# A change to a kernel

A Trainium2 kernel in raw Bass. Each change is traced through the code before it is run; then its result is given, and at the end why.

## The inputs

From the reference program:

~~~python
D_MODEL = 1024
BATCH = 1
SEQ = 512
DEPTH = 1
GRID_W = 64
CTX_LEN = 256
N_MIX_GROUPS = 4
D_GROUP = D_MODEL // N_MIX_GROUPS
D_MIX = N_MIX_GROUPS * D_GROUP
A_HEADS = 4
A_QK = 32
A_V = D_GROUP // A_HEADS
Q_BLOCK = 128
ROPE_BASE = 10000.0
B_HEADS = 4
B_DIM = D_GROUP // B_HEADS
WIN_R = 8
WIN_C = 16
POOL_SIZES = (2, 4, 8, 16)
POOL_CH = D_GROUP // len(POOL_SIZES)
HY_CH = D_GROUP
HY_ORDER = 2
HY_SHORT = 3
HY_BANDS = 16
HY_EMB = 1 + 2 * HY_BANDS
HY_HIDDEN = 64
HY_SIN_FREQ = 1.0
HY_MIN_DECAY = math.log(1e-2) / 1.5
HY_MAX_DECAY = math.log(1e-2) / 0.3
D_IN = 2 * A_HEADS * 2 * A_QK + A_HEADS * A_V + 3 * B_HEADS * B_DIM + D_GROUP + (HY_ORDER + 1) * HY_CH
N_EXPERTS = 16
N_EXPERT_GROUPS = 4
TOPK_GROUPS = 1
TOP_K = 2
D_EXPERT = 512
EPS = 1e-6
F32 = jnp.float32
DEPTH_2 = 2
N_META = 16
BLOCK = 128
META_PAD = BLOCK - N_META
RMS_EPS = 1e-6
NEG_INF = -1e30
LRU_WIDTH = D_MODEL // 2
LRU_HEADS = 8
LRU_BLOCK_W = LRU_WIDTH // LRU_HEADS
CONV_W = 4
LRU_C = 8.0
def setup_inputs(seed=0):
    out = dict(first_inputs(seed))
    for name, value in second_inputs(seed + 1).items():
        if name != "x":
            out[name + "_2"] = value
    return out
def setup_inputs(seed=0):
    import zlib
    import numpy as np
    out = dict(_drawn_inputs(seed))
    spreads = {}
    factors = {'a_lambda': 8.0,
     'b_rpb': 8.0,
     'mix_norm_ab_2': 3.708,
     'lru_b_a_2': 44.077,
     'lru_b_i_2': 32.54,
     'q_norm_2': 8.0,
     'k_norm_2': 8.0,
     'attn_sinks_2': 200.0,
     'mix_norm_ret_2': 75.863,
     'lru_conv_b_2': 4.927,
     'ffn_norm_2': 8.0}
    for name, (base, spread) in spreads.items():
        noise = np.random.default_rng([zlib.crc32(name.encode()), seed]).standard_normal(out[name].shape)
        drawn = base * np.exp(spread * noise) if base else spread * noise
        out[name] = jnp.asarray(drawn.astype(out[name].dtype))
    for name, factor in factors.items():
        out[name] = (out[name] * factor).astype(out[name].dtype)
    return out
~~~

## The kernel

This version passes the check below. Parts that the changes do not touch are left out, as marked.

~~~python
import math
from contextlib import ExitStack
import concourse.bass as bass
from concourse import mybir
ALU = mybir.AluOpType
ACT = mybir.ActivationFunctionType
AX_X = mybir.AxisListType.X
F32 = mybir.dt.float32
U32 = mybir.dt.uint32
I32 = mybir.dt.int32
P = 128
D = 1024
KT = D // P
S = 512
C = 256
META = 16
T2 = META + S
HALF2 = T2 // 2
NKEY = C + S
ST = S // P
NKT = NKEY // P
GRID = 64
WIN_R, WIN_C = 8, 16
HEADS = 4
# ... lines 25 to 39 left out
STREAM = [
    ("mod1", 16),
# ... lines 42 to 65 left out
CONST = [("ident", 128), ("ones", 128), ("head_ones", 128), ("swap_a", 128), ("swap_q", 128),
# ... lines 67 to 76 left out
    def __init__(self, banks, order, after, released, order_step=0, free_step=0):
        self.bank, self.banks, self.order, self.after, self.released = banks[0], banks, order, after, released
        self.order_step, self.free_step = order_step, free_step
class Banks:
# ... lines 81 to 86 left out
        after = sorted({self.last[b] for b in banks if self.last[b] is not None})
# ... lines 88 to 94 left out
    def many(self, n, banks=tuple(range(8))):
        out = []
        for _ in range(n):
            out.append(self.take(banks[self.turn % len(banks)]))
            self.turn += 1
        return out
    def loop_on(self, pattern, turns):
        out = [self.take(bank) for bank in pattern]
        for p in out:
            p.order_step, p.free_step = len(pattern), pattern.count(p.bank)
        self.order += len(pattern) * (turns - 1)
        for bank in set(pattern):
            self.releases[bank] += (turns - 1) * pattern.count(bank)
            self.last[bank] = (bank, self.releases[bank])
        return out
    def settle(self):
        waits = sorted({x for x in self.last if x is not None})
        self.last = [(b, self.releases[b]) if self.releases[b] else None for b in range(8)]
        self.turn = 0
        return waits
    def own_banks(self):
        assert all(self.last[b] == (b, self.releases[b]) for b in range(8))
    def loop(self, n, turns, banks):
        assert n % len(banks) == 0
        out = [self.take(banks[i % len(banks)]) for i in range(n)]
        for p in out:
            p.order_step, p.free_step = n, n // len(banks)
        self.order += n * (turns - 1)
        for b in banks:
            self.releases[b] += (turns - 1) * (n // len(banks))
            self.last[b] = (b, self.releases[b])
        self.turn = 0
        return out
def seven_banks(pair):
    a, b, c = (3 * (pair % 2) + i for i in range(3))
    return [b, a, b, c, b, c, b]
P1, P2, P6, P5, P7, P3, P4 = range(7)
FF_PAIRS, FF_LOOPED, FF_BODY = FFT - 1, 12, 6
FF_HALF = FFT // 2
def rows_of_pair(seven, odd):
    return (seven[P7], seven[P4]) if odd else (seven[P2], seven[P3])
def sevens(products):
    return [products[i:i + 7] for i in range(0, len(products), 7)]
def plan():
    b = Banks()
# ... lines 140 to 148 stand in the diff
        r["hy_t", o] = b.many(4)
        r["hy_f", o] = b.many(4)
        r["hy_i", o] = b.many(2)
    for name, n in (("aq", 2), ("ak", 4), ("rope", 4), ("bq", 2), ("bk", 4), ("pool", 2), ("v", NKT),
                    ("pool_w", 2)):
        r[name] = b.many(n)
    def scores(s, kind):
        if s < len(STEPS):
            r["scores", s, kind] = b.take(0, 1, 2) if kind == "A" else b.take(3, 4)
    def turned(s, kind):
        r["T", s, kind] = [b.take(5), b.take(6)]
    def weighed(s, kind):
        if s >= 0:
            r["PV", s, kind] = b.take(6)
    scores(0, "A")
    scores(0, "B")
    for s in range(len(STEPS)):
        scores(s + 1, "A")
        turned(s, "A")
        weighed(s - 1, "B")
        scores(s + 1, "B")
        turned(s, "B")
        if s % 2 == 1:
            r["out_1", s // 2] = b.take(7)
        weighed(s, "A")
        if s in OUT_AT:
            r["OT", OUT_AT[s]] = [b.take(5), b.take(6)]
    weighed(len(STEPS) - 1, "B")
    r["mod2"] = [b.take(0)]
    r["OT", ST - 1] = [b.take(5), b.take(6)]
    b.turn = 1
    r["w_out"] = b.many(8)
    r["mod2"] += b.many(1)
    r["ms_2"], = b.many(1)
    r["mod2"] += b.many(1)
    r["router"], = b.many(1)
    r["rows"] = b.many(8)
    r["rank"], = b.many(1)
    r["slots"], = b.many(1)
    r["before_jobs"] = b.settle()
    r["moe_out"] = b.many(8)
    r["ms_f"], = b.many(1)
    r["ms_ab"] = b.many(2)
# ... lines 192 to 197 left out
    r["ab_v"] = b.many(5)
# ... lines 199 to 214 left out
    r["ab_out"] = b.many(16)
    for n, halves in ((0, 2), (1, 1)):
# ... lines 217 to 223 left out
        if n == 0:
            r["ms_ret"] = b.many(2)
# ... lines 226 to 258 left out
for _name, _n in (("ms_x", 1), ("ms_c", 1), ("ms_2", 1), ("ms_f", 1), ("ms_ab", 2), ("qk_ms", 5),
# ... lines 260 to 270 left out
def two_blocks(nc, d):
# ... lines 272 to 275 left out
    with ExitStack() as ctx:
# ... lines 277 to 282 left out
        h_flat = sb("normed", KT * NKEY)
# ... lines 284 to 286 left out
        rstd = sb("rstd", T2 + C)
        tiny = sb("tiny", 640)
        arena = sb("arena", 23552)
        ps = ctx.enter_context(nc.psum_tensor("products", [P, 8, 512], F32))
        h1 = h_flat[:, :].rearrange("p (k t) -> p k t", k=KT)
        h2 = h_flat[:, 0:KT * T2].rearrange("p (k t) -> p k t", k=KT)
# ... lines 293 to 308 left out
        ident, ones, head_ones = con("ident"), con("ones"), con("head_ones")
        eps = tiny[:, 0:1]
        silu_c = piece(tiny, 2, KT, 2)
        mod1 = piece(tiny, 18, 16, 2)
# ... lines 313 to 315 left out
        conv_rs = tiny[:, 106:110]
# ... lines 317 to 338 left out
        sq_c = piece(arena, 15352, KT, C)
# ... lines 340 to 342 left out
        sin1, sin2 = h_flat[:, 4736:5248], h_flat[:, 5248:5760]
        ctx_raw = piece(h_flat, 0, KT, C)
        f_in = h_flat[:, 2048:2048 + f_n]
# ... lines 346 to 348 left out
        f_sq = mix[:, :, :].rearrange("p k t -> p (k t)")[:, 0:4096].rearrange(
# ... lines 350 to 353 left out
        spec = piece(arena, 9216, 2, ST, 256)
        prod_t = piece(arena, 14348, 2, 2, 256)
        z1 = piece(arena, 15372, 2, S)
        y_t = piece(arena, 16396, S)
        bias = piece(arena, 17656, HEADS, 15, GRID)
        rope_a = piece(arena, 21496, 2, S)
        pool_inv = piece(arena, 22520, 2, S)
        pool_w = piece(arena, 17400, 2, P)
        aq = piece(arena, 0, 2, S)
        ak = piece(arena, 1024, 2, NKEY)
        bq = piece(arena, 2560, 2, S)
        bk = piece(arena, 3584, 2, NKEY)
        vals = piece(arena, 5120, NKT, 2, 256)
        o_tok = piece(arena, 8192, 2, 2, 256)
        prob_a = piece(arena, 9216, 2, NKEY)
        prob_b = arena[:, 10752:10752 + NKEY]
        prob_t = piece(arena, 12288, 2, NKT, P)
        raw_a = piece(arena, 13824, 4, S)
        o_sq = arena[:, 13824:13824 + 256]
        part_out = [arena[:, a:a + S] for a in [14080 + S * m for m in range(6)] + [21496, 21496 + S]]
        acc2 = piece(h_flat, D, 4, TILE)
        mod_term = h_flat[:, 5 * D:6 * D]
        pool_u = piece(arena, 9216, 2, S + 16)
        pool_s = [piece(arena, 10272 + 1056 * i, 2, S + 16) for i in range(4)]
        pool_y = piece(arena, 9216 + 1056 * 5, 2, S)
        sq_a = piece(arena, 0, KT, T2)
        rows = piece(arena, 0, ST, D)
        job_in = arena[:, 4096:5120]
        job_t = piece(arena, 5120, KT, P)
        silu_t = arena[:, 6144:6656]
        hid = piece(arena, 6656, 4, P)
        job_out = piece(arena, 7168, 2, S)
        got = piece(arena, 8192, 2, ST, D)
        both = piece(arena, 0, ST, D)
        rt = [piece(arena, 16384 + 64 * i, ST, EXPERTS) for i in range(18)]
        place = piece(arena, 17536, 2, ST)
        gate_c = piece(arena, 17552, 2, ST)
        job_e = arena[:, 17568:17568 + JOBS]
        job_i = arena[:, 17600:17600 + JOBS].bitcast(I32)
        n_jobs_i = arena[:, 17632:17633].bitcast(I32)
        slot_hot = piece(arena, 8192, 2 * ST, P)
# ... lines 395 to 400 stand in the diff
        result_now = arena[:, 18182:18183].bitcast(U32)
        token_rows = nc.dram_tensor("token_rows", (S, D), F32, kind="Internal").ap()
        results = nc.dram_tensor("results", (2 * S + P, D), F32, kind="Internal").ap()
        xr = piece(arena, 0, 4, 3 + T2)
        gate = piece(arena, 2124, 4, T2)
        qk = piece(arena, 4236, 5, T2)
        val2 = piece(arena, 6876, 5, P)
        xc = piece(arena, 7516, 4, T2)
        g_r = piece(arena, 9628, 4, T2)
        g_i = piece(arena, 11740, 4, T2)
        g_a = piece(arena, 13852, 4, T2)
        g_m = piece(arena, 15964, 4, T2)
        rope_q = piece(arena, 18076, 2, T2)
        swa_mask = arena[:, 19132:19564]
        qk_sq = piece(arena, 19564, 5, T2)
        qk_rs = piece(arena, 13852, 5, T2)
        rope_t = piece(arena, 16492, 2, T2)
        prob2 = piece(arena, 19564, 2, 4, 272)
        prob2_t = piece(h_flat, 4224, 4, 384)
        act_w = piece(arena, 0, FFT, T2)
        raw_h = [piece(arena, 11616, KT, T2), piece(arena, 14880, KT, S)]
        act_t = [piece(arena, 11616 + 2904 * i, FF_HALF, HALF2) for i in range(3)]
        norm_t = [piece(arena, 20328, 4, HALF2), piece(arena, 21384, 4, HALF2), piece(h_flat, 4224, 4, HALF2)]
        part_w = [piece(arena, 22440, 3, HALF2), piece(h_flat, 5280, 3, HALF2)]
        sums_w = piece(mix[:, :, :].rearrange("p k t -> p (k t)"), 0, 2, 4, 512)
        sums_d = piece(h_flat, 0, 4, FF_HALF * P)
        sq_b = piece(arena, 18976, KT, S)
        ret_y = piece(arena, 0, 16, S)
        ret_q = piece(arena, 8192, 2, S)
        ret_k = piece(arena, 9216, 2, T2)
        ret_v = piece(arena, 10272, 5, S)
        ret_g = piece(arena, 12832, 4, S)
        ret_o = piece(arena, 14880, 4, S)
        ret_sq = piece(arena, 16928, 4, S)
        decay_r = piece(arena, 18976, RET_HEADS, T2)
        rope_r = piece(arena, 21088, 2, T2)
        rot_t = piece(arena, 22144, 2, HALF2)
        mix_flat = mix[:, :, :].rearrange("p k t -> p (k t)")
        ret_s = mix[:, 0:5, 0:S]
        ret_t = [piece(mix_flat, 0, 4, HALF2), piece(h_flat, 4224, 4, HALF2), piece(mix_flat, 1056, 4, HALF2),
                 piece(mix_flat, 2640, 4, HALF2)]
        ret_sums = piece(arena, 14880, 2, 4, 512)
        part_r = [piece(arena, 22672, 3, HALF2), piece(h_flat, 5280, 3, HALF2)]
# ... lines 444 to 449 left out
        done = sem("products_done")
        bank_free = [sem(f"bank_free_{i}") for i in range(8)]
# ... lines 452 to 454 left out
        dft_in, att_in, swa_in, ret_in = (sem(n + "_in") for n in ("dft", "att", "swa", "ret"))
        filter_rest_in = sem("filter_rest_in")
        eps_set = sem("eps_set")
        sin_arg, sin_ready, filter_sq, filter_rs, spec_in = (sem(n) for n in (
            "sin_arg", "sin_ready", "filter_squares", "filter_norms", "spectra_inputs"))
        silu_ready = sem("silu_c_ready")
        squares = sem("squares_ready")
        squares_summed = sem("squares_summed")
        rstd_ready = sem("rstd_ready")
# ... lines 464 to 500 left out
        def bank(p, n=512):
            return ps[:, p.bank, 0:n]
# ... lines 503 to 510 left out
        def ready(eng, p, it=None):
            eng.wait_ge(done, plus(p.order + 1, p.order_step, it))
        def read(eng, p, it=None):
            eng.wait_ge(bank_free[p.bank], plus(p.released, p.free_step, it))
# ... lines 515 to 541 left out
        def _(sp):
            mod1_end = START["mod1"] + 16
# ... lines 544 to 609 left out
        def _(pool):
# ... lines 611 to 617 left out
            for to, name in ((bias, "bias"), (rope_a, "rope_a"), (pool_inv, "pool_inv"), (pool_w, "pool_w")):
                pool.dma_start(to, d[name]).then_inc(att_in, 16)
            ready(pool, r["mod1"])
# ... lines 621 to 637 left out
            def waited(before):
                pool.wait_ge(passed, before)
                pool.tensor_tensor(pool_turn, ones[:, 0:1], ones[:, 0:1], ALU.mult).then_inc(passed, 1)
# ... lines 641 to 679 left out
        def _(pe):
            made = [0]
            tile_no = [0]
            def fill(p, it=None):
                for b, v in p.after:
                    pe.wait_ge(bank_free[b], plus(v, p.free_step, it))
            def finish(p, ins):
                assert p.order == made[0], (p.order, made[0])
                made[0] += 1
                ins.then_inc(done, 1)
# ... lines 690 to 697 left out
            def linear(w, acts, products, pieces, before=None, it=None, tile_first=True):
                kt = w.shape[1]
                for j, (p, (at, n)) in enumerate(zip(products, pieces)):
                    fill(p, it)
                    for k in range(kt):
                        if before is not None and j == 0:
                            before(k)
                        m = pe.matmul(bank(p, n), w[:, k, :], acts[:, k, at:at + n], start=(k == 0), stop=(k == kt - 1))
                        if tile_first and j == 0 and k == 0:
                            begin(m)
                    finish(p, m)
            def k8(w):
                return w.rearrange("p (k m) -> p k m", k=KT)
            def mean_square(sq, products, pieces, base, it=None):
                for p in products:
                    fill(p, it)
                for k in range(KT):
                    pe.wait_ge(squares, base + k + 1)
                    for p, (at, n) in zip(products, pieces):
                        m = pe.matmul(bank(p, n), ones, sq[:, k, at:at + n], start=(k == 0), stop=(k == KT - 1))
                        if k == KT - 1:
                            finish(p, m)
            def summed_square(sq, products, pieces, count):
                pe.wait_ge(squares_summed, count)
                for p, (at, n) in zip(products, pieces):
                    fill(p)
                    finish(p, pe.matmul(bank(p, n), ones, sq[:, 0, at:at + n], start=True, stop=True))
            def filters():
                pe.wait_ge(filter_in, 16)
                p = r["f_h1"]
                fill(p)
                finish(p, pe.matmul(bank(p)[0:64], fil("w1")[0:33], fil("z")[0:33], start=True, stop=True))
                p = r["f_h2"]
                fill(p)
                pe.wait_ge(sin_ready, 1)
                finish(p, pe.matmul(bank(p)[0:64], fil("w2")[0:64], sin1[0:64], start=True, stop=True))
                pe.wait_ge(sin_ready, 2)
                pe.wait_ge(eps_set, 1)
                pe.wait_ge(filter_rest_in, 16)
                for i, p in enumerate(r["f_h3"]):
                    tt, half = i // 2, i % 2
# ... lines 739 to 757 stand in the diff
                    for c in range(2):
                        p = r["f_spec"][2 * kt + c]
                        fill(p)
                        for tt in range(ST):
                            m = pe.matmul(bank(p), w[:, c, tt, :], filt[:, tt, :, 0, :] if c == 0 else diff[:, tt],
                                          start=(tt == 0), stop=(tt == ST - 1))
                            if c == 0 and tt == 0:
                                begin(m)
# ... lines 766 to 773 stand in the diff
                for i in range(16):
                    for v in range(2):
# ... lines 776 to 781 stand in the diff
                    w = k8(weights("hyena", i))
                    linear(w, h1, [r["hy"][i]], [(C, S)], before=(lambda k: pe.wait_ge(h_ready, KT + k + 1)) if i == 0 else None)
                pe.wait_ge(dft_in, 16)
                for o in range(2):
                    for tt in range(ST):
                        p = r["hy_t", o][tt]
                        fill(p)
                        for c in range(2):
                            if o == 0:
                                pe.wait_ge(conv_ready, c + 1)
                            else:
                                pe.wait_ge(z_ready, c + 1)
                            sig = hy[:, c] if o == 0 else z1[:, c]
                            m = pe.transpose(ps[:, p.bank, c * P:(c + 1) * P], sig[:, tt * P:(tt + 1) * P], ident)
                        finish(p, m)
                    for kt in range(ST):
                        p = r["hy_f", o][kt]
                        fill(p)
                        for c in range(2):
                            for tt in range(ST):
                                if kt == 0 and c == 0:
                                    read(pe, r["hy_t", o][tt])
                                m = pe.matmul(ps[:, p.bank, c * 256:(c + 1) * 256], dft[:, c, tt, kt * P:(kt + 1) * P],
                                              sig_t[:, tt], start=(tt == 0), stop=(tt == ST - 1))
                        finish(p, m)
                    for c in range(2):
                        p = r["hy_i", o][c]
                        fill(p)
                        for kt in range(ST):
                            if c == 0:
                                pe.wait_ge(spec_ready, ST * o + kt + 1)
                            for part in range(2):
                                m = pe.matmul(bank(p), spec[:, part, kt, c * P:(c + 1) * P], dft[:, part, kt, :],
                                              start=(kt == 0 and part == 0), stop=(kt == ST - 1 and part == 1))
                        finish(p, m)
            def projections():
                for i in range(2):
                    linear(k8(weights("mixers", i)), h1, [r["aq"][i]], [(C, S)])
                for i in range(2):
                    linear(k8(weights("mixers", 2 + i)), h1, r["ak"][2 * i:2 * i + 2], [(C, S), (0, C)])
                for i in range(4):
# ... lines 823 to 826 left out
                for i in range(2):
                    linear(k8(weights("mixers", 4 + i)), h1, [r["bq"][i]], [(C, S)])
                for i in range(2):
                    linear(k8(weights("mixers", 6 + i)), h1, r["bk"][2 * i:2 * i + 2], [(C, S), (0, C)])
                for i in range(2):
                    linear(k8(weights("mixers", 8 + i)), h1, [r["pool"][i]], [(C, S)])
# ... lines 833 to 848 left out
            def attentions():
                def scores(s, kind):
# ... lines 851 to 856 left out
                    if kind == "A":
                        for c, at, key, width in ((0, 0, 0, 512), (1, NKEY, 0, 256), (1, 1024, 256, 512), (0, 512, 512, 256)):
                            rows_ = slice(o + 32 * c, o + 32 * c + 32)
                            if at == 512:
                                pe.wait_ge(half_scored, s + 1)
                            m = pe.matmul(wide(p, 2 * NKEY)[:, at:at + width], aq[rows_, h // 2, t * P:(t + 1) * P],
                                          ak[rows_, h // 2, key:key + width], start=True, stop=True)
# ... lines 864 to 942 left out
            def modulation_2(j, parts):
# ... lines 944 to 947 left out
                for n, part in enumerate(parts):
                    for i in range(8):
                        m = pe.matmul(ps[:, p.bank, 8 * n + i:8 * n + i + 1], acc2[:, part, i * P:(i + 1) * P], ones[:, 0:1],
# ... lines 951 to 986 left out
            def ranks():
# ... lines 988 to 990 left out
                for t in range(ST):
                    for u in range(t + 1):
                        pe.matmul(ps[:, p.bank, t * EXPERTS:(t + 1) * EXPERTS], con("earlier") if u == t else ones, rt[11][:, u, :],
                                  start=(u == 0), stop=(u == t))
                for u in range(ST):
                    m = pe.matmul(ps[:, p.bank, 64:64 + EXPERTS], ones, rt[11][:, u, :], start=(u == 0), stop=(u == ST - 1))
# ... lines 997 to 1050 left out
            def ab_in():
                mean_square(mix[:, :, :], [r["ms_f"]], [(0, S)], 3 * KT)
                mean_square(mix[:, :, :], r["ms_ab"], HALVES2, 4 * KT)
# ... lines 1054 to 1161 left out
            def product(p, kt, n, left, right, it=None, fresh=False):
                fill(p, it)
                for k in range(kt):
                    m = pe.matmul(bank(p, n), left(k), right(k), start=(fresh and k == 0), stop=(k == kt - 1),
                                  skip_group_check=True)
# ... lines 1167 to 1170 left out
            def gate_up(n, name, i, seven, width, pair, it=None):
                base = (4 if n == 0 else 6) * KT
# ... lines 1173 to 1176 left out
                for k in range(4):
                    pe.wait_ge(h_ready, base + k + 1)
                begin(product(seven[P1], 4, width, lambda k: w1[:, k], lambda k: h2[:, k, 0:width], it, fresh=True))
                for k in range(4, KT):
                    pe.wait_ge(h_ready, base + k + 1)
# ... lines 1182 to 1193 left out
            def ffn(n):
# ... lines 1195 to 1223 left out
                with pe.Fori(0, 2) as it:
                    for j in range(2):
# ... lines 1226 to 1242 left out
                        for k in range(H):
                            m = pe.matmul(bank(p, width), w[4][:, k] if k < 8 else w[5][:, k - 5], t4[:, k, 0:width],
                                          start=False, stop=(k == H - 1), skip_group_check=True)
# ... lines 1246 to 1252 left out
            def retention():
# ... lines 1254 to 1257 left out
                with pe.Fori(0, RET_HEADS) as it:
# ... lines 1259 to 1265 left out
                    for k in range(KT):
                        o = 32 * (k % 4)
                        m = pe.matmul(ps[o:o + META, p.bank, :], h2[:, k, S:T2], w[k // 2][:, k % 2, :], start=(k < 4), stop=(k >= 4),
                                      skip_group_check=True)
# ... lines 1270 to 1298 left out
                    for i, p in enumerate(r["ret", "o"]):
                        fill(p, it)
                        for t in range(5):
# ... lines 1302 to 1305 left out
                            m = pe.matmul(ps[:, p.bank, at:S], ret_v[0:n, t, i * P:(i + 1) * P], ret_s[0:n, t, at:S],
                                          start=(t == 0), stop=(t == 4), skip_group_check=True)
# ... lines 1308 to 1310 left out
                    for i in range(4):
                        pe.wait_ge(ret_sqr, it * 4 + i + 1)
                        m = pe.matmul(bank(p), ones, ret_sq[:, i], start=(i == 0), stop=(i == 3))
# ... lines 1314 to 1354 left out
            filters()
            modulation()
            hyena()
            projections()
            attentions()
            first_out()
            router()
            experts()
            ab_in()
            lru()
            swa()
            ab_out()
            ffn(0)
            retention()
            ret_out()
            ffn(1)
        @block.scalar
        def _(act):
            me = Steps(act, act_step)
            def squares_of(src, dst, n, before=None):
                for k in range(KT):
                    if before is not None:
                        before(k)
                    act.activation(dst[:, k, 0:n], src[:, k], ACT.Square, scale=D ** -0.5).then_inc(squares, 1)
            def root(p_list, pieces, out):
                for p, (at, n) in zip(p_list, pieces):
                    ready(act, p)
                    act.activation(out[:, at:at + n], bank(p, n), ACT.Ln, bias=eps).then_inc(bank_free[p.bank], 1)
                for p, (at, n) in zip(p_list, pieces):
                    read(act, p)
                    act.activation(out[:, at:at + n], out[:, at:at + n], ACT.Exp, scale=-0.5).then_inc(rstd_ready, 1)
            def copy(p, out, src, scale=1.0, it=None):
                ready(act, p, it)
                act.activation(out, src, ACT.Copy, scale=scale).then_inc(bank_free[p.bank], 1)
            def filters():
                act.wait_ge(small_in, 16)
                act.activation(silu_c, par("c").rearrange("p (k v) -> p k v", k=KT), ACT.Silu).then_inc(silu_ready, 1)
                for i, out in enumerate((sin1, sin2)):
                    act.wait_ge(sin_arg, i + 1)
                    act.activation(out[0:64], arg[0:64, 0], ACT.Sin).then_inc(sin_ready, 1)
                for tt in range(ST):
# ... lines 1396 to 1407 stand in the diff
                squares_of(ctx_raw, sq_c, C)
                spectra(0, 2)
            def spectra(first, last):
                for i, p in enumerate(r["f_spec"]):
# ... lines 1412 to 1419 stand in the diff
                    act.activation(h1[:, k, 0:C], h1[:, k, 0:C], ACT.Identity, bias=mod1[:, k, 1:2]).then_inc(h_ready, 1)
                for k in range(KT):
                    act.wait_ge(scaled, KT + k + 1)
                    act.activation(h1[:, k, C:], h1[:, k, C:], ACT.Identity, bias=mod1[:, k, 0:1]).then_inc(h_ready, 1)
                spectra(2, ST)
            def hyena():
                for i in range(6):
                    copy(r["hy"][i], hy_raw[:, i, 1:S + 1], bank(r["hy"][i]))
                for o in range(2):
                    for tt, p in enumerate(r["hy_t", o]):
                        if o == 0 and tt == 0:
                            act.wait_ge(conv_ready, 6)
                        copy(p, sig_t[:, tt], bank(p, 256))
            def projections():
                scale = 32 ** -0.5
                act.wait_ge(mixed, 2)
                for i in range(2):
                    copy(r["aq"][i], raw_a[:, i], bank(r["aq"][i]), scale)
                for i in range(2):
                    copy(r["ak"][2 * i], raw_a[:, 2 + i], bank(r["ak"][2 * i]))
                    copy(r["ak"][2 * i + 1], ak[:, i, 0:C], bank(r["ak"][2 * i + 1], C))
                for i in range(2):
                    copy(r["bq"][i], bq[:, i], bank(r["bq"][i]), DH ** -0.5)
                for i in range(2):
                    copy(r["bk"][2 * i], bk[:, i, C:], bank(r["bk"][2 * i]))
                    copy(r["bk"][2 * i + 1], bk[:, i, 0:C], bank(r["bk"][2 * i + 1], C))
                for i in range(2):
                    copy(r["pool"][i], pool_u[:, i, 8:8 + S], bank(r["pool"][i]))
                for t in range(NKT):
                    copy(r["v"][t], vals[:, t], bank(r["v"][t]).rearrange("p (a c) -> p a c", a=2))
            def attentions():
                act.wait_ge(lam_arg, 1)
                act.activation(lam_t[:, 66:68], lam_t[:, 64:66], ACT.Exp).then_inc(lam_exp, 1)
                def exps(s, kind):
                    if s == len(STEPS):
                        return
                    p = r["scores", s, kind]
                    act.wait_ge(max_a if kind == "A" else max_b, s + 1)
                    for c in range(2 if kind == "A" else 1):
                        i = c if kind == "A" else 2
                        to, of = (prob_a[:, c], wide(p, 2 * NKEY)[:, c * NKEY:(c + 1) * NKEY]) if kind == "A" else (prob_b, wide(p, NKEY))
                        ins = act.activation(to, of, ACT.Exp, bias=neg_max[:, s % 2, i:i + 1], accum_out=row_sum[:, s % 2, i:i + 1])
                    ins.then_inc(bank_free[p.bank], 1)
                def turned(s, kind):
                    for j, p in enumerate(r["T", s, kind]):
                        n = 4 if j == 0 else 2
                        copy(p, prob_t[:, "AB".index(kind), 4 * j:4 * j + n], bank(p, n * P).rearrange("p (k q) -> p k q", k=n))
                def weighed(s, kind):
# ... lines 1468 to 1471 left out
                    copy(p, o_tok[:, t % 2, "AB".index(kind), h * DH:(h + 1) * DH], bank(p, DH),
                         row_inv[:, s % 2, 0:1] if kind == "A" else row_inv[:, s % 2, 2:3])
                def roots(t):
                    act.wait_ge(sub_sum, t + 1)
                    act.activation(sub_ln, sub_ms, ACT.Ln, bias=eps, scale=1.0 / DH).then_inc(sub_logs, 1)
                    act.wait_ge(sub_logs, t + 1)
                    act.activation(sub_rs, sub_ln, ACT.Exp, scale=-0.5).then_inc(sub_root, 1)
                def feature_major(t):
                    for a, p in enumerate(r["OT", t]):
                        copy(p, mix[:, 2 * a:2 * a + 2, t * P:(t + 1) * P], bank(p, 2 * P).rearrange("p (c q) -> p c q", c=2),
# ... lines 1482 to 1484 left out
                for s in range(len(STEPS)):
# ... lines 1486 to 1492 left out
                    if s % HEADS == 0 and s > 0:
                        roots(s // HEADS - 1)
# ... lines 1495 to 1497 left out
                roots(ST - 1)
                feature_major(ST - 1)
            def router():
                squares_of(x[:, :, META:T2], sq_a, S, lambda k: read(act, r["w_out"][k]))
                root([r["ms_2"]], [(0, S)], rstd)
                for k in range(KT):
                    act.wait_ge(scaled, 2 * KT + k + 1)
                    act.activation(h2[:, k, 0:S], h2[:, k, 0:S], ACT.Identity, bias=mod2[:, 8 + k:9 + k]).then_inc(h_ready, 1)
                read(act, r["router"])
                act.activation(rt[1], rt[0], ACT.Exp).then_inc(route_exp, 1)
                for i, p in enumerate(r["rows"]):
                    copy(p, rows[:, i // 2, (i % 2) * 512:(i % 2 + 1) * 512], bank(p))
# ... lines 1510 to 1526 left out
            def ab_in():
                squares_of(x[:, :, META:T2], mix, S, lambda k: read(act, r["moe_out"][k]))
                root([r["ms_f"]], [(0, S)], rstd)
                squares_of(x[:, :, :], mix, T2, lambda k: act.wait_ge(x_normed, k + 1))
                root(r["ms_ab"], HALVES2, rstd)
                for i in QK_ORDER:
                    copy_halves(r["qk"][i], qk[:, i])
                    read(act, r["qk"][i])
                    act.activation(qk_sq[:, i], qk[:, i], ACT.Square, scale=DH ** -0.5).then_inc(qk_sqr, 1)
                for t, p in enumerate(r["ab_v"]):
                    n = swa_queries(t)[1]
                    copy(p, val2[0:n, t], ps[0:n, p.bank, 0:P])
                for i in QK_ORDER:
                    p = r["qk_ms"][i]
                    ready(act, p)
                    act.activation(halves_of(qk_rs[:, i]), both_halves(p), ACT.Ln, bias=eps).then_inc(bank_free[p.bank], 1)
                for i in QK_ORDER:
                    read(act, r["qk_ms"][i])
                    act.activation(qk_rs[:, i], qk_rs[:, i], ACT.Exp, scale=-0.5).then_inc(rstd_ready, 1)
                act.wait_ge(lru_y, 1)
                act.activation(lru_t[:, 4:8], lru_t[:, 0:4], ACT.Exp, scale=-1.0).then_inc(lru_e, 1)
# ... lines 1548 to 1552 left out
            def lru():
                for i in range(4):
                    for g, (out, b) in enumerate(((g_r, "b_a"), (g_i, "b_i"))):
                        p = r["lru"][i, g]
                        ready(act, p)
                        act.activation(halves_of(out[:, i]), both_halves(p), ACT.Sigmoid, bias=par(b)[:, i:i + 1])\
                           .then_inc(bank_free[p.bank], 1)
            def lru_gains():
                act.wait_ge(lru_cr, 1)
                for i in range(4):
                    read(act, r["lru"][i, 0])
                    act.activation(g_a[:, i], g_r[:, i], ACT.Exp, scale=lru_c[:, i:i + 1]).then_inc(lru_act, 1)
                for i in range(4):
                    act.activation(g_r[:, i], g_r[:, i], ACT.Tanh, scale=lru_c[:, i:i + 1]).then_inc(lru_act, 1)
            def lru_roots():
                for i in range(4):
                    act.wait_ge(lru_m, i + 1)
                    act.activation(g_m[:, i], g_m[:, i], ACT.Sqrt, scale=-1.0).then_inc(lru_s, 1)
# ... lines 1571 to 1575 left out
            def swa():
                swa_exps(0)
                for i, (t, a) in enumerate(GROUPS):
# ... lines 1579 to 1590 left out
                    if i < 8:
                        at, n = HALVES2[i % 2]
                        copy(r["gate", i], gate[:, i // 2, at:at + n], bank(r["gate", i], n))
# ... lines 1594 to 1599 left out
            def swa_exps(i):
# ... lines 1601 to 1604 left out
                act.activation(sink_e[0:nq, i % 2], sink_d[0:nq, i % 2], ACT.Exp).then_inc(swa_exp, 1)
                for hh in range(4):
                    ins = act.activation(prob2[0:nq, i % 2, hh, 0:col + n], ps[0:nq, hh, 0:col + n], ACT.Exp,
                                         bias=neg_max[0:nq, i % 2, hh:hh + 1], accum_out=row_sum[0:nq, i % 2, hh:hh + 1])
                ins.then_inc(bank_free[p.bank], 1)
            def ffn(n):
# ... lines 1611 to 1615 left out
                raw, sq = raw_h[n], sq_a if n == 0 else sq_b
                gain = par("norm_ffn")[:, 8 * n:8 * n + 8]
                width = T2 if n == 0 else S
                def square(k):
                    act.activation(sq[:, k, 0:width], x[:, k, t0:T2], ACT.Square, scale=D ** -0.5).then_inc(squares, 1)
                def with_gain(k):
                    act.activation(raw[:, k], x[:, k, t0:T2], ACT.Copy, scale=gain[:, k:k + 1]).then_inc(raw_ready, 1)
# ... lines 1623 to 1638 left out
                root(r["ffn_ms", n], pieces, rstd)
# ... lines 1640 to 1643 left out
                def gate(i, seven, it=None):
                    p1, u2, p5 = (part_w[i % 2][:, j, 0:w] for j in range(3))
                    copy(seven[P1], p1, bank(seven[P1], w), it=it)
                    read(act, seven[P2], it)
                    act.activation(p1, p1, ACT.Silu).then_inc(wide_silu, 1)
                    copy(seven[P6], u2, bank(seven[P6], w), it=it)
                    copy(seven[P5], p5, bank(seven[P5], w), it=it)
# ... lines 1651 to 1657 left out
            def retention():
# ... lines 1659 to 1662 left out
                root(r["ms_ret"], HALVES2, rstd)
                with act.Fori(0, RET_HEADS) as it:
                    for t, p in enumerate(r["ret", "v"][0:4]):
                        copy(p, ret_v[:, t], bank(p), it=it)
                    cut = HALF2 - META
                    for j, name in enumerate(("q", "k", "g0", "g1")):
                        seven = r["ret", name]
                        p1, u2, p5 = (part_r[j % 2][:, i] for i in range(3))
                        copy(seven[P1], p1, bank(seven[P1], HALF2), it=it)
# ... lines 1672 to 1675 left out
                        copy(seven[P6], u2, bank(seven[P6], HALF2), it=it)
                        copy(seven[P5], p5, bank(seven[P5], HALF2), it=it)
# ... lines 1678 to 1685 left out
                    for i, p in enumerate(r["ret", "o"]):
                        copy(p, ret_o[:, i], bank(p), it=it)
# ... lines 1688 to 1691 left out
                    act.activation(rstd[:, 0:S], bank(p), ACT.Ln, bias=eps, scale=1.0 / 512).then_inc(bank_free[p.bank], 1)
                    read(act, p, it)
                    act.activation(rstd[:, 0:S], rstd[:, 0:S], ACT.Exp, scale=-0.5).then_inc(ret_rs, 1)
# ... lines 1695 to 1708 left out
        def _(dve):
# ... lines 1710 to 1714 left out
            def add_square(sq, k, base, w):
                dve.wait_ge(squares, base + k + 1)
                if k > 0:
                    ins = tt_(sq[:, 0, 0:w], sq[:, 0, 0:w], sq[:, k, 0:w], ALU.add)
# ... lines 1719 to 1722 left out
            def norm(gain, src, dst, n, rs, sem_, root):
                dve.wait_ge(rstd_ready, ROOTS[root])
# ... lines 1725 to 1727 left out
            def mod_terms(first, last):
                for i in range(first, last):
                    n = START["mod1"] + i
# ... lines 1731 to 1760 left out
            def filters():
                dve.memset(eps, EPS)
                dve.memset(sin2[64:65], 1.0).then_inc(eps_set, 1)
# ... lines 1764 to 1787 left out
                dve.wait_ge(filter_sq, ST)
# ... lines 1789 to 1796 left out
            def modulation():
                p = r["mod1"]
                ready(dve, p)
                tt_(mod1, ps[:, p.bank, 0:32].rearrange("p (m v) -> p m v", m=16), bcast(par("ada_b")[:, 0:16], 2, 2), ALU.add)\
                    .then_inc(bank_free[p.bank], 1)
                read(dve, p)
                stt(gain1, mod1[:, 8:16], 1.0, bcast(par("norm1_g"), 2, 2), ALU.add, ALU.mult).then_inc(mod1_ready, 1)
                dve.wait_ge(mod1_ready, 1)
                dve.wait_ge(rstd_ready, ROOTS["ms_c"])
                for j, k in enumerate(range(KT - 1, -1, -1)):
                    stt(h1[:, k, 0:C], ctx_raw[:, k], gain1[:, k, 1:2], rstd[:, T2:T2 + C], ALU.mult, ALU.mult).then_inc(scaled, 1)
                    dve.wait_ge(scaled, j + 1)
                norm(gain1[:, :, 0], x[:, :, META:T2], h1[:, :, C:], S, rstd[:, 0:S], scaled, "ms_x")
            def hyena():
# ... lines 1811 to 1825 left out
                dve.wait_ge(filter_rs, 1)
# ... lines 1827 to 1829 left out
                for o in range(2):
# ... lines 1831 to 1839 left out
                    for c, p in enumerate(r["hy_i", o]):
                        sig = hy[:, c] if o == 0 else z1[:, c]
                        ready(dve, p)
                        ts(y_t, bank(p), conv_rs[:, 2 * o + c:2 * o + c + 1], None, ALU.mult).then_inc(bank_free[p.bank], 1)
# ... lines 1844 to 1848 left out
            def projections():
# ... lines 1850 to 1853 left out
                for i in range(4):
                    p = r["rope"][i]
                    to = aq[:, i] if i < 2 else ak[:, i - 2, C:]
# ... lines 1857 to 1877 left out
                link(dve.tensor_tensor_scan(lane, ones, ones, -1.0, ALU.mult, ALU.add))
# ... lines 1879 to 1883 left out
                for h in range(HEADS):
                    ins = tt_(bias[:, h], bias[:, h], bcast(con("win_mask"), 1, 15), ALU.add)
# ... lines 1886 to 1894 left out
            def attentions():
                def maxima(s, kind):
# ... lines 1897 to 1904 left out
                    else:
                        sc = wide(p, NKEY)
                        b = bias[:, h, 7 - 2 * t:15 - 2 * t, :].rearrange("p a b -> p (a b)")
                        link(tt_(sc[:, C:NKEY], sc[:, C:NKEY], b, ALU.add))
# ... lines 1909 to 1969 left out
            def router():
# ... lines 1971 to 1973 left out
                norm(gain2, x[:, :, META:T2], h2, S, rstd[:, 0:S], scaled, "ms_2")
# ... lines 1975 to 2034 left out
                link(dve.tensor_tensor_scan(end, ones[:, 0:EXPERTS], n_job, 0.0, ALU.mult, ALU.add))
# ... lines 2036 to 2084 left out
            def ab_in():
                norm(par("final_g"), x[:, :, META:T2], x[:, :, META:T2], S, rstd[:, 0:S], x_normed, "ms_f")
                norm(par("norm_ab"), x, h2, T2, rstd[:, 0:T2], h_ready, "ms_ab")
            def lru():
# ... lines 2089 to 2113 left out
                for j, i in enumerate(QK_ORDER):
                    g = qk_gain[:, 0:1] if i < 4 else qk_gain[:, 1:2]
                    dve.wait_ge(rstd_ready, ROOTS["qk_ms"] - 5 + j + 1)
# ... lines 2117 to 2203 left out
            def ffn(n):
# ... lines 2205 to 2272 left out
                dve.wait_ge(rstd_ready, ROOTS["ffn_ms", n])
                gain = par("norm_ffn")[:, 8 * n:8 * n + 8]
                def normed(k):
                    return stt(h2[:, k, 0:width], x[:, k, t0:T2], gain[:, k:k + 1], rstd[:, 0:width], ALU.mult, ALU.mult)
                base = (4 if n == 0 else 6) * KT
# ... lines 2278 to 2281 left out
                dve.wait_ge(h_ready, base + KT)
# ... lines 2283 to 2291 left out
                rs = [rstd[:, 0:w], rstd[:, w:width]]
# ... lines 2293 to 2334 left out
            def retention():
                norm(par("norm_ret"), x, h2, T2, rstd[:, 0:T2], h_ready, "ms_ret")
# ... lines 2337 to 2363 left out
                with dve.Fori(0, RET_HEADS) as it:
# ... lines 2365 to 2425 left out
                    for i in range(4):
                        ins = tt_(ret_o[:, i], ret_o[:, i], rstd[:, 0:S], ALU.mult)
# ... lines 2428 to 2511 left out
def shape_constants():
# ... lines 2513 to 2515 left out
    ones = np.ones((P, P))
    head_ones = np.kron(np.eye(2), np.ones((DH, DH)))
# ... lines 2518 to 2525 left out
    out["const"] = np.concatenate([np.eye(P), ones, head_ones, swap_a, swap_q, win, falling, earlier], 1)
# ... lines 2527 to 2536 left out
    on = (r < 16)[:, None]
# ... lines 2538 to 2567 left out
def lay_out(x, c, ctx, c_ctx, norm1_g, norm2_g, ada_w, ada_b, w_in, w_out, a_lambda, a_subln_g, b_rpb,
# ... lines 2569 to 2642 left out
    parts = {"dft": k["dft"], "mod1": ada[:16], "hyena": hy[[4, 5, 0, 1, 2, 3]], "mixers": mixers, "values": values,
# ... lines 2644 to 2672 left out
    bias = np.concatenate([picked[:, :, 1:16], picked[:, :, 0:15]], 0)
# ... lines 2674 to 2681 left out
    arrays = {
        "weights": weights, "experts": np.stack(moe), "small": small, "const": k["const"], "filter": filt,
        "x": feature_major(np.asarray(x)[0]), "ctx": feature_major(np.asarray(ctx)[0]),
        "meta": feature_major(meta_tokens_2), "bias": bias, "pool_w": pool, "pool_inv": k["pool_inv"],
# ... lines 2686 to 2702 left out
~~~

## The check

Each version is built for the chip and then run in the instruction-level simulator with its race detector on. The run must end, and the outputs must be finite and agree with the reference within bounds. A version can fail by a data race, a semaphore race, a deadlock, NaN or inf, wrong values, a read of memory that it has not written, or a refusal by the build. The simulator fills memory that was never written with NaN and refuses most reads of bytes that still belong to an earlier tile. The race detector takes semaphore waits and drains, with what follows from them, as order. Queue order serves between TensorE's matmuls and transposes, except in the row-tile case below; on another engine it does not order a compute instruction's write after an earlier compute instruction's read, whatever the distance. It also counts as data races, when nothing orders them, two engines on one PSUM bank and 32-partition quadrant, reads included; two matmuls from different row tiles of one tiling mode into one bank and quadrant; and two Pool instructions in which different Q7 cores both read or both write the same 16 partitions, the cores being counted from each operand's start partition. A wait on an engine's compute instruction covers its earlier compute instructions. Most reads of SBUF or PSUM bytes last written under another tensor's name are refused, padding included.

## Change 1, to the kernel above

~~~diff
--- before.py
+++ after.py
@@ -140,9 +140,9 @@
     r = {}
     r["f_h1"], r["f_h2"] = b.many(2)
     r["f_h3"] = b.many(8)
-    r["f_norm"], = b.many(1)
+    r["f_sum"], = b.many(1)
     r["f_spec"] = b.many(4)
-    r["ms_x"], r["ms_c"], r["mod1"] = b.many(3)
+    r["f_norm"], r["x_sum"], r["c_sum"], r["mod1"], r["ms_x"], r["ms_c"] = b.many(6)
     r["f_spec"] += b.many(4)
     r["hy"] = b.many(6)
     for o in range(2):
@@ -395,6 +395,8 @@
         job_hot = piece(arena, 9216, 2 * ST, JOBS)
         job_of, slot_of = arena[:, 9440:9448], arena[:, 9448:9456]
         result_f, gather_f, slot_t = (arena[:, 9456 + JOBS * i:9456 + JOBS * (i + 1)] for i in range(3))
+        f_rows = arena[:, 14336:14336 + S]
+        x_rows, c_rows = h_flat[:, 4736:4736 + S], h_flat[:, 5248:5248 + C]
         gather_i = arena[:, 18120:18120 + JOBS].bitcast(U32)
         result_i = arena[:, 18150:18150 + JOBS].bitcast(U32)
         gather_now = arena[:, 18180:18181].bitcast(U32)
@@ -739,19 +741,37 @@
                     fill(p)
                     finish(p, pe.matmul(bank(p), sin2[0:65, tt * P:(tt + 1) * P],
                                         fil("w3")[0:65, half * 512:(half + 1) * 512], start=True, stop=True))
-                p = r["f_norm"]
+                p = r["f_sum"]
                 fill(p)
-                pe.wait_ge(filter_sq, ST)
                 pe.wait_ge(const_in, 16)
-                for o in range(2):
-                    for c in range(2):
-                        for i in range(2 * ST):
-                            m = pe.matmul(ps[:, p.bank, 2 * o + c:2 * o + c + 1], f_sq[:, i // 2, o, i % 2, c * P:(c + 1) * P],
-                                          ones[:, 0:1], start=(i == 0), stop=(i == 2 * ST - 1))
+                for i in range(2 * ST):
+                    if i % 2 == 0:
+                        pe.wait_ge(filter_sq, i // 2 + 1)
+                    o = 32 * (i % 4)
+                    m = pe.matmul(ps[o:o + 32, p.bank, :].rearrange("p (o c) -> p o c", o=2), ones[:, 0:32], f_sq[:, i // 2, :, i % 2, :],
+                                  start=(i < 4), stop=(i >= 4), skip_group_check=True)
                 finish(p, m)
                 pe.wait_ge(spec_in, 1)
                 tile_no[0] += 16
                 spectra(0, 2)
+                p = r["f_norm"]
+                fill(p)
+                read(pe, r["f_sum"])
+                for i in range(4):
+                    m = pe.matmul(ps[:, p.bank, i:i + 1], f_rows[:, i * P:(i + 1) * P], ones[:, 0:1], start=True, stop=True)
+                finish(p, m)
+            def group_sums(sq, p, n, base):
+                fill(p)
+                for k in range(KT):
+                    pe.wait_ge(squares, base + k + 1)
+                    o = 32 * (k % 4)
+                    m = pe.matmul(ps[o:o + 32, p.bank, 0:n], ones[:, 0:32], sq[:, k, 0:n], start=(k < 4), stop=(k >= 4),
+                                  skip_group_check=True)
+                finish(p, m)
+            def sum_groups(rows_, p, n, source):
+                fill(p)
+                read(pe, source)
+                finish(p, pe.matmul(bank(p, n), ones, rows_, start=True, stop=True))
             def spectra(first, last):
                 for kt in range(first, last):
                     w = weights("dft", kt).rearrange("p (c t k) -> p c t k", c=2, t=ST)
@@ -766,8 +786,8 @@
                         finish(p, m)
             def modulation():
                 sq = mix[:, :, :]
-                mean_square(sq, [r["ms_x"]], [(0, S)], 0)
-                mean_square(sq_c, [r["ms_c"]], [(0, C)], KT)
+                group_sums(sq, r["x_sum"], S, 0)
+                group_sums(sq_c, r["c_sum"], C, KT)
                 p = r["mod1"]
                 fill(p)
                 pe.wait_ge(mod_read, 16)
@@ -776,6 +796,8 @@
                         m = pe.matmul(ps[:, p.bank, 2 * i + v:2 * i + v + 1], acc1[:, i // 8, v, (i % 8) * P:(i % 8 + 1) * P],
                                       ones[:, 0:1], start=True, stop=True)
                 finish(p, m)
+                sum_groups(x_rows, r["ms_x"], S, r["x_sum"])
+                sum_groups(c_rows, r["ms_c"], C, r["c_sum"])
                 spectra(2, ST)
             def hyena():
                 for i in range(6):
@@ -1396,12 +1418,7 @@
                     read(act, r["f_h3"][2 * tt])
                     read(act, r["f_h3"][2 * tt + 1])
                     act.activation(f_sq[:, tt], filt[:, tt], ACT.Square).then_inc(filter_sq, 1)
-                p = r["f_norm"]
-                ready(act, p)
-                act.wait_ge(eps_set, 1)
-                act.activation(conv_rs, ps[:, p.bank, 0:4], ACT.Ln, bias=eps).then_inc(bank_free[p.bank], 1)
-                read(act, p)
-                act.activation(conv_rs, conv_rs, ACT.Exp, scale=-0.5).then_inc(filter_rs, 1)
+                copy(r["f_sum"], f_rows, bank(r["f_sum"]))
                 act.wait_ge(x_in, 32)
                 squares_of(x[:, :, META:T2], mix, S)
                 act.wait_ge(ctx_in, 16)
@@ -1412,8 +1429,21 @@
                     if first <= i // 2 < last:
                         copy(p, (kc, ks)[i % 2][:, i // 2], bank(p).rearrange("p (o c) -> p o c", o=2), scale=1.0 / S)
             def modulation():
-                root([r["ms_x"]], [(0, S)], rstd)
-                root([r["ms_c"]], [(0, C)], rstd[:, T2:T2 + C])
+                copy(r["x_sum"], x_rows, bank(r["x_sum"]))
+                copy(r["c_sum"], c_rows, bank(r["c_sum"], C))
+                roots = ((r["ms_x"], S, rstd[:, 0:S]), (r["ms_c"], C, rstd[:, T2:T2 + C]))
+                p = r["f_norm"]
+                ready(act, p)
+                act.wait_ge(eps_set, 1)
+                act.activation(conv_rs, ps[:, p.bank, 0:4], ACT.Ln, bias=eps, scale=1.0 / 32).then_inc(bank_free[p.bank], 1)
+                for p, n, out in roots:
+                    ready(act, p)
+                    act.activation(out, bank(p, n), ACT.Ln, bias=eps, scale=1.0 / 32).then_inc(bank_free[p.bank], 1)
+                for p, n, out in roots:
+                    read(act, p)
+                    act.activation(out, out, ACT.Exp, scale=-0.5).then_inc(rstd_ready, 1)
+                read(act, r["f_norm"])
+                act.activation(conv_rs, conv_rs, ACT.Exp, scale=-0.5).then_inc(filter_rs, 1)
                 act.wait_ge(mod1_ready, 1)
                 for j, k in enumerate([7, 6, 5, 4, 3, 2, 1, 0]):
                     act.wait_ge(scaled, KT)
~~~

### Trace

1. The hunks in order.
- `plan()`: `f_norm` becomes `f_sum` in its old place. After the first four `f_spec` come six products: `f_norm, x_sum, c_sum, mod1, ms_x, ms_c`.
- New views: `f_rows` is arena 14336:14848, `x_rows` is h_flat 4736:5248, `c_rows` is h_flat 5248:5504.
- PE `filters`: eight matmuls into four 32-partition strips, then spectra(0, 2), then four narrow matmuls into `f_norm`. New helpers are `group_sums` and `sum_groups`.
- PE `modulation`: the sums of x and ctx are split around `mod1`.
- ACT `filters`: the root of `f_norm` leaves and a copy to `f_rows` enters.
- ACT `modulation`: two copies, three Ln, three Exp with scale 1/32.

2. Do the orders match the `finish` assertion? The plan gives f_h1 0, f_h2 1, f_h3 2–9, f_sum 10, f_spec 11–14, f_norm 15, x_sum 16, c_sum 17, mod1 18, ms_x 19, ms_c 20, f_spec 21–24, hy from 25. PE finishes f_sum, four spectra, f_norm, x_sum, c_sum, mod1, ms_x, ms_c and four spectra. The assertion holds at each.

3. Banks, with turn starting at 0: f_h1 0, f_h2 1, f_h3 2–7,0,1, f_sum 2, f_spec 3–6, f_norm 7, x_sum 0, c_sum 1, mod1 2, ms_x 3, ms_c 4, f_spec 5,6,7,0, hy 1–6. Three more products shift every later rotation by three until `b.turn = 1`. Each later product takes its `after` from `self.last`, so its waits shift with it, and `take` in attention names its banks outright.

4. Is the strip matmul legal and complete? Stationary `ones[:, 0:32]` is K=128, M=32, and the output starts at 0, 32, 64 or 96. That is one row tile and four column tiles. The Trainium skill's PSUM page says different column tiles may access one bank at once; only different row tiles may not. The moving operand is [P,2,256], 512 columns, and the output is 512 fp32, one bank.

5. Accumulation flags. i=0 starts strip 0, i=3 starts strip 96, i=4 adds to strip 0, i=7 adds to strip 96. Could the start of i=1 clear the bits of strip 0? The zero region is the bank times the quadrants written, so it clears partitions 32–63 only. All 128 partitions hold data before the copy, which rules out stale rows in `f_rows`.

6. Value of the filter norm. Each strip holds 32 equal rows with a quarter of the eight terms. Summing 128 partitions of `f_rows` gives 32 times the old sum. Column i reads `f_rows[:, i*P:(i+1)*P]`; in "(o c)" order that is o = i // 2, c half = i % 2, the old column `2 * o + c`. ACT computes func(scale·in + bias), so `scale=1.0 / 32` restores the sum before eps is added. For x and ctx, k=0..7 land the same way, `ones` gives every partition 32 times the mean square, and 1/32 again matches.

7. Waits lost with the removed ACT block. `ready(act, f_norm)` protected `f_sq` in mix from `squares_of(x, mix)`. Now `copy(r["f_sum"], ...)` waits for done ≥ 11, after all eight readings of `f_sq`. PE's wait for filter_sq ≥ 4 became 1, 2, 3, 4 at i=0, 2, 4, 6, and each pair reads only `f_sq[:, i // 2]`. `eps_set` is still waited for before the first Ln with `bias=eps`.

8. `f_rows`: ACT writes it and increments bank_free[2]; PE waits with `read(pe, r["f_sum"])` before reading. Who else touches 14336:14848? `prod_t` (14348:15372) is DVE's in hyena. DVE gets there only after `rstd_ready` reaches `ROOTS["ms_c"]`, which follows ms_c done, later than f_norm on PE. `sq_c` begins at 15352, past the end. The addresses of `filt`, `diff`, `kc`, `ks`, `acc1` and `hy_raw` are left out, so their distance from `f_rows` cannot be read.

9. `x_rows` and `c_rows` lie on `sin1` and `sin2`, in the same named tensor. `sin1` was last read by f_h2 and `sin2` by f_h3. ACT writes `x_rows` after done ≥ 17 and `c_rows` after done ≥ 18, well past them. The memset of `sin2[64:65]` was seen by PE through `eps_set` before f_h3, so that write is ordered too. `f_in` starts at 2048; its length is left out, but it already sat beside `sin1`.

10. Does `h1` overwrite the rows too soon? h1[:,7,0:C] is 5376:5632, over `c_rows`; h1[:,6,0:C] is 4608:4864, over `x_rows`. DVE first waits for `ROOTS["ms_c"]`, 2. Both Exp increments follow `read` of banks 3 and 4, themselves after ms_x and ms_c are done. PE's readings are therefore complete.

`mod_term` is h_flat 5120:6144 and would cross `c_rows` if the first modulation used it. Those lines are left out. It stands beside `acc2`, and the same span already crossed the live `sin2`.

11. Root order. rstd_ready gets 1 from x and 2 from ctx, as before. Ln and Exp in place are separated by bank_free waits on 3, 4 and 7. Bank 3 is refilled for ms_x only after ACT copied f_spec[0], and bank 4 likewise after f_spec[1].

12. Is there a cycle? PE at f_norm needs ACT's f_sum copy, which needs only f_sum. PE at f_spec needs spec_in from DVE and free banks 3–6, whose f_h3 readings are past. ACT's spectra(0, 2) follow PE's spectra. PE at ms_x needs ACT's x_sum copy, ACT's next item. At mod1, bank 2 is free after the f_sum copy. ACT then reads f_norm, ms_x and ms_c before waiting for `mod1_ready`. DVE in hyena waits for `filter_rs`, incremented before that wait. Every chain advances.

13. mod1 now precedes ms_x and ms_c. Pool's `ready(pool, r["mod1"])` guards work partly left out. The large inputs, mix and `sq_c`, are still consumed by x_sum and c_sum before mod1, and `f_rows` by f_norm. Only `x_rows` and `c_rows` are read later, and no printed Pool line writes them.

14. Weighing: no printed line yields a fault. The riskiest access is `f_rows` in arena 14336:14848 beside unseen views; its read is closed by `read(pe, r["f_sum"])`, and the reuse of h_flat by `dve.wait_ge(rstd_ready, ROOTS["ms_c"])`. Should it fail, an unseen overlap with those rows would be the likely cause. The forecast is a pass.

Verdict before the run: it passes the check (chance of passing: 82 in 100).

### Result

The version passed the check.

## Why change 1 passed

A near version failed with a data race:

~~~text
RaceCondition: Single-core race (core 0)
WRITE(arena) without proper synchronization with prior op WRITE(arena) that updates att_in to 16, but this WRITE only waited on att_in >= 0. The prior op is SDMA packets on SWDGE queue 0 (qPoolDynamic) engines 0,1,2,3,4,5,6,7,8,9,10,11,12,13,14,15 (#7 on engine 0).
Prior Instruction I-704 :  PL DMACopy out=[dt.float32@arena_set+17656:[[23552, 128], [1, 3840]]] in=[dt.float32@in_bias_set:[[3840, 128], [1, 3840]]] queue=qPoolDynamic mode=Copy oob_is_err=True cce_op=AluOpType.bypass single_packet=False ant_dge_precooked=False  update:S[att_in]+=16
[cut]
~~~

From that version to this one:

~~~diff
--- before.py
+++ after.py
@@ -396,6 +396,6 @@
         job_of, slot_of = arena[:, 9440:9448], arena[:, 9448:9456]
         result_f, gather_f, slot_t = (arena[:, 9456 + JOBS * i:9456 + JOBS * (i + 1)] for i in range(3))
-        f_rows = arena[:, 19448:19448 + S]
-        x_rows, c_rows = arena[:, 19960:19960 + S], arena[:, 20472:20472 + C]
+        f_rows = arena[:, 14336:14336 + S]
+        x_rows, c_rows = h_flat[:, 4736:4736 + S], h_flat[:, 5248:5248 + C]
         gather_i = arena[:, 18120:18120 + JOBS].bitcast(U32)
         result_i = arena[:, 18150:18150 + JOBS].bitcast(U32)
~~~

The easiest place to break it is where the new row buffers are put, because ACT writes them early. Pool issues `pool.dma_start(to, d[name]).then_inc(att_in, 16)` for `bias` before its `ready(pool, r["mod1"])`, and the printed ACT code has no wait on `att_in` before the new copies.

`bias` fills arena 17656:21496. In the near version the rows were at arena 19448:19960, 19960:20472 and 20472:20728, all inside it. The message names the `bias` load at `arena_set+17656` (I-704) as the prior write. It says the later arena write had waited only on `att_in >= 0`. The later instruction is cut, but likely it is one of the row copies, first among them `copy(r["f_sum"], f_rows, ...)`. Besides the race, the two would have claimed the same bytes.

Here `f_rows = arena[:, 14336:14336 + S]` ends at 14848, below `pool_w` at 17400 and `bias` at 17656. The other two rows are in `h_flat`, on the spent `sin1` and `sin2`. Their reuse by `h1` follows the wait on `ROOTS["ms_c"]`, and `prod_t`, which overlaps `f_rows`, is written later still. The rule, from the message, is that a write over a DMA's destination must be ordered after that DMA's completion, for example by a wait on its semaphore.

On a chip. No chip run of this version is shown, and a pass in the simulator leaves that open.

The trace in hindsight. The forecast was right. Steps 8 to 10 decide it: the rows' addresses, `read(pe, r["f_sum"])` before PE reads `f_rows`, and the wait on `ROOTS["ms_c"]` before `h1` covers the `h_flat` rows. Step 1 is loosely worded: `scale=1.0 / 32` is on the three Ln only, and the Exp keep `scale=-0.5`. Step 8's list of who else touches 14336:14848 is incomplete: the printed `raw_a` (13824:15872) and `part_out` also cross it, though the printed ACT writes of `raw_a` come in `projections`, after ACT has read `f_norm`. There is a further gap: step 8 tests `prod_t` and `sq_c` but not Pool's early loads into `pool_w`, `bias`, `rope_a` and `pool_inv`, the hazard that the near version met. All four start at 17400 or above, so the printed views close it. Steps 8, 9, 10 and 13 leaned on left-out lines: the addresses of `filt`, `kc` and `acc1`, the length of `f_in`, the use of `mod_term`, and part of Pool's work. The value 2 for `ROOTS["ms_c"]` is inferred, not printed. The pass settles these doubts for the simulator only.

To carry over. When a change adds a scratch view written early in a hand-laid arena, compare its span with the destinations of loads already issued by other queues, as well as with the compute buffers near it, and look for the writer's wait on the load's semaphore.
